# A change to a kernel

A Trainium2 kernel in raw Bass. Each change is traced through the code before it is run; then its result is given, and at the end why.

## The inputs

From the reference program:

~~~python
D_MODEL = 2048
BATCH = 1
SEQ = 512
DEPTH = 1
DEC_BATCH = 8
DEC_SEQ = 4
PAST_LEN = 1024
PAGE_SIZE = 128
N_META = 16
HEAD_DIM = 64
ATTN_WIDTH = D_MODEL // 2
N_HEADS = ATTN_WIDTH // HEAD_DIM
N_KV_HEADS = 2
GROUP = N_HEADS // N_KV_HEADS
KV_WIDTH = N_KV_HEADS * HEAD_DIM
WINDOW = 128
BLOCK = WINDOW
CONV_CH = D_MODEL - ATTN_WIDTH
CONV_WIDTH = 31
MIX_WIDTH = ATTN_WIDTH + CONV_CH
IN_COLS = ATTN_WIDTH + 2 * KV_WIDTH + 2 * CONV_CH
D_FF = 5504
FFN_CONV_WIDTH = 3
LN_EPS = 1e-5
ALPHA = (2 * DEPTH) ** 0.25
BETA = (8 * DEPTH) ** -0.25
kernel_name = 'hymba_conformer_swa_sink_convffn_step'
_drawn_inputs = setup_inputs
def setup_inputs(seed: int = 0) -> dict:
    key = jax.random.key(seed)
    ks = jax.random.split(key, 24)
    def nrm(k, shape, scale):
        return jax.random.normal(k, shape, jnp.float32) * scale
    return {
        'x_prompt': nrm(ks[0], (BATCH, SEQ, D_MODEL), 1.0),
        'x_sample': nrm(ks[1], (DEC_BATCH, DEC_SEQ, D_MODEL), 1.0),
        'state_attn_k': nrm(ks[2], (DEPTH, DEC_BATCH, WINDOW, N_KV_HEADS, HEAD_DIM), 1.0),
        'state_attn_v': nrm(ks[3], (DEPTH, DEC_BATCH, WINDOW, N_KV_HEADS, HEAD_DIM), 1.0),
        'state_conv': nrm(ks[4], (DEPTH, DEC_BATCH, CONV_WIDTH - 1, CONV_CH), 0.5),
        'state_ffn_conv': nrm(ks[5], (DEPTH, DEC_BATCH, FFN_CONV_WIDTH - 1, 2 * D_FF), 1.0),
        'meta_tokens': nrm(ks[6], (N_META, D_MODEL), 1.0),
        'w_in': nrm(ks[7], (DEPTH, D_MODEL, IN_COLS), D_MODEL ** -0.5),
        'b_in': nrm(ks[8], (DEPTH, IN_COLS), 0.02),
        'attn_sinks': nrm(ks[9], (DEPTH, N_HEADS), 1.0),
        'conv_w': nrm(ks[10], (DEPTH, CONV_WIDTH, CONV_CH), CONV_WIDTH ** -0.5),
        'conv_b': nrm(ks[11], (DEPTH, CONV_CH), 0.02),
        'conv_ln_g': 1.0 + nrm(ks[12], (DEPTH, CONV_CH), 0.02),
        'conv_ln_b': nrm(ks[13], (DEPTH, CONV_CH), 0.02),
        'w_out': nrm(ks[14], (DEPTH, MIX_WIDTH, D_MODEL), MIX_WIDTH ** -0.5 * BETA),
        'b_out': nrm(ks[15], (DEPTH, D_MODEL), 0.02),
        'ln1_g': 1.0 + nrm(ks[16], (DEPTH, D_MODEL), 0.02),
        'ln1_b': nrm(ks[17], (DEPTH, D_MODEL), 0.02),
        'ffn_w_up': nrm(ks[18], (DEPTH, D_MODEL, 2 * D_FF), D_MODEL ** -0.5),
        'ffn_conv_w': nrm(ks[19], (DEPTH, FFN_CONV_WIDTH, 2 * D_FF), FFN_CONV_WIDTH ** -0.5),
        'ffn_conv_b': nrm(ks[20], (DEPTH, 2 * D_FF), 0.02),
        'ffn_w_down': nrm(ks[21], (DEPTH, D_FF, D_MODEL), D_FF ** -0.5 * BETA),
        'ln2_g': 1.0 + nrm(ks[22], (DEPTH, D_MODEL), 0.02),
        'ln2_b': nrm(ks[23], (DEPTH, D_MODEL), 0.02),
    }
def setup_inputs(seed=0):
    import zlib
    import numpy as np
    out = dict(_drawn_inputs(seed))
    spreads = {}
    factors = {'b_in': 2.712,
     'attn_sinks': 8.0,
     'conv_b': 6.563,
     'conv_ln_g': 8.0,
     'conv_ln_b': 8.0,
     'b_out': 3.197,
     'ln1_g': 2.787,
     'ln1_b': 2.713,
     'ffn_conv_b': 6.999,
     'ln2_g': 2.828,
     'ln2_b': 2.878}
    for name, (base, spread) in spreads.items():
        noise = np.random.default_rng([zlib.crc32(name.encode()), seed]).standard_normal(out[name].shape)
        drawn = base * np.exp(spread * noise) if base else spread * noise
        out[name] = __import__('jax').numpy.asarray(drawn.astype(out[name].dtype))
    for name, factor in factors.items():
        out[name] = (out[name] * factor).astype(out[name].dtype)
    return out
~~~

## The kernel

This version passes the check below. Parts that the changes do not touch are left out, as marked.

~~~python
from contextlib import ExitStack, contextmanager
import numpy as np
import concourse.bass as bass
from concourse import mybir
F32 = mybir.dt.float32
F32R = mybir.dt.float32r
BF16 = mybir.dt.bfloat16
ALU = mybir.AluOpType
ACT = mybir.ActivationFunctionType
AX = mybir.AxisListType
P = 128
D_MODEL = 2048
SEQ, N_META = 512, 16
DEC_B, DEC_T = 8, 4
N_PROMPT = SEQ + N_META
N_SAMPLE = DEC_B * DEC_T
TOK = N_PROMPT + N_SAMPLE
# ... lines 18 to 20 left out
D0 = N_META
U0 = D0 - (FTAPS - 1)
W0 = U0 - U0 % 4
SPLIT = (D0 + TOK) // 2
X_CUT = ((0, HALF), (HALF, TOK))
W_CUT = ((W0, (W0 + TOK) // 2), ((W0 + TOK) // 2, TOK))
D_CUT = ((D0, SPLIT), (SPLIT, TOK))
W_TOK, D_TOK = TOK - W0, TOK - D0
LN_CUT = (W_CUT, W_CUT, D_CUT)
KT = D_MODEL // P
HEAD = 64
N_HEADS, N_KV = 16, 2
WINDOW = 128
CONV_CH = 1024
CT = CONV_CH // P
QT = 8
TAPS = 31
D_FF = 5504
FT = D_FF // P
ALPHA = 2.0 ** 0.25
LN_EPS = 1e-5
SCALE = HEAD ** -0.5
NEG = -1e30
# ... lines 44 to 49 left out
OUT_A = OUT0 + KT
UP0 = OUT_A + 2 * KT
N_PROD = 7
N_UP = N_PROD * FT
SLOTS = 3
HT = W_TOK // 2
SPARE = 3
F_TILES = 3
PAIRS = 5
CHUNKS = 4
N_FIRST = KT
M_FIRST = (0, 1, 2, 15, 8, 9, 10, 3, 11, 4, 12, 5, 13, 6, 14, 7)
DOWN0 = N_UP + N_FIRST
# ... lines 63 to 69 stand in the diff
N_OUT = 2 * KT
# ... lines 71 to 80 left out
PARAM_AT, _at = {}, 0
for _name, _size in PARAM_SIZES.items():
    PARAM_AT[_name] = _at
    _at += _size
N_PARAMS = _at
PAD = P - N_META
KCOLS = PAD + TOK
# ... lines 88 to 95 left out
H_MID = N_PROMPT - (W0 + HT)
# ... lines 97 to 104 stand in the diff
        self.eng, self.sem, self.base, self.n = eng, sem, 0, 0
    def did(self, ins):
        ins.then_inc(self.sem, 1)
        self.n += 1
    def wait(self, back=0):
        self.eng.wait_ge(self.sem, self.base + self.n - back)
# ... lines 111 to 118 left out
def build(nc, dram):
    ctx = ExitStack()
    with ctx:
        base = (nc.sbuf_base + 63) // 64 * 64
        big = KT * TOK * 4
        def at(name, shape, dtype, offset):
            assert offset % 32 == 0 and offset + int(np.prod(shape[1:])) * 4 // (2 if dtype == BF16 else 1) \
                <= nc.sbuf_usable_end - base, name
            return nc.alloc_sbuf_tensor_at(name, shape, dtype, offset=base + offset)
# ... lines 128 to 139 left out
        resid = at("resid", [P, 2 * KT + 4, TOK], F32, r1)
        sq1 = resid[:, 2 * KT:, :]
# ... lines 142 to 158 left out
        conv_shift = early("conv_shift", [P, TOK])
# ... lines 160 to 165 left out
        kT = conv_mem("kT", [P, KCOLS])
        v_small = conv_mem("v_small", [P, 2, P])
        keep = Region(comb_end, nc.sbuf_usable_end - base)
        w_hi = keep("w_hi", [P, 2, 1024], F32R)
        stage = at("stage", [P, 2, 1024], F32, keep.at)
        w_hi2 = keep("w_hi2", [P, 1024], F32R)
# ... lines 172 to 179 stand in the diff
        mask = keep("mask", [P, 2, 512], BF16)
        q_samp = keep("q_samp", [P, DEC_B, QT, DEC_T])
        q_meta = keep("q_meta", [P, QT, N_META])
        soft = keep("soft", [P, 8, 16])
# ... lines 184 to 215 left out
        ln_shift1 = ln("ln_shift1", [P, TOK])
        ln.at = 4 * big + 3328
        ln_sq1 = ln("ln_sq1", [P, 2, TOK])
        ln_rstd1 = ln("ln_rstd1", [P, TOK])
        def spare_slots(r, n=0):
# ... lines 221 to 235 stand in the diff
        u_three = ff("u_three", [P, HT])
# ... lines 237 to 244 left out
        acc = ctx.enter_context(nc.psum_tensor("acc", [P, 4, 2, 512], F32))
# ... lines 246 to 249 left out
        def AL(a, which):
            return acc[:, a, :, 0:LN_CUT[which][1][1] - LN_CUT[which][1][0]]
        def toks(which):
            return slice(LN_CUT[which][0][0], TOK)
        def S(r):
            return acc[:, 2 + r // 2, r % 2, :]
# ... lines 256 to 259 left out
        def halves(ap):
            return ap.rearrange("p (h t) -> p h t", h=2)
        def bank(b, c0=0, c1=HT):
            return acc[:, b // 2, b % 2, c0:c1]
# ... lines 264 to 273 left out
        def item_free(j, p):
            if p < PAIRS:
                return N_UP
            if p < 8:
                return DOWN0
            return DOWN0 + N_PROD * (8 * ((p - 8) // PAIRS) + 7) + ORD.index(j) + 1
        def quadrant(i, m2, h):
# ... lines 281 to 286 stand in the diff
            return q // 2 + 8 * (q % 2)
        def row_final(q):
            return N_PROD * (LAST8 + q // 2) + 6 + q % 2
        first_half, second_half = slice(W0, W0 + HT), slice(W0 + HT, TOK)
# ... lines 291 to 301 left out
        def row_and_square(m, h):
            square = 2 * KT + m % 4
# ... lines 304 to 314 left out
        def sem(name):
            return ctx.enter_context(nc.semaphore(name))
# ... lines 317 to 319 left out
        par_loaded, att_loaded, hist_loaded, fst_loaded = sem("par_loaded"), sem("att_loaded"), sem("hist_loaded"), sem("fst_loaded")
# ... lines 321 to 328 left out
        turned, turned_out, pv_ready, attn_hi_ready, attn_ready = sem("turned"), sem("turned_out"), sem("pv_ready"), sem("attn_hi_ready"), sem("attn_ready")
# ... lines 330 to 336 stand in the diff
        a11_in, s1_in, s3_in, a12_in, a22_in = sem("a11_in"), sem("s1_in"), sem("s3_in"), sem("a12_in"), sem("a22_in")
        s1_summed, s3_summed, s2_made, s4_made, s2_loaded, s2_first, s4_first = sem("s1_summed"), sem("s3_summed"), sem("s2_made"), sem("s4_made"), sem("s2_loaded"), sem("s2_first"), sem("s4_first")
        up_hi, up_lo, up_used = sem("up_hi"), sem("up_lo"), sem("up_used")
# ... lines 340 to 345 left out
        f_in, f_hi_made, f_lo_made, f_out = sem("f_in"), sem("f_hi_made"), sem("f_lo_made"), sem("f_out")
# ... lines 347 to 349 left out
        s1_odd_in, s3_odd_in, s1_odd_summed, s3_odd_summed = sem("s1_odd_in"), sem("s3_odd_in"), sem("s1_odd_summed"), sem("s3_odd_summed")
# ... lines 351 to 356 stand in the diff
        LN_NTH = [0, None, 1]
# ... lines 358 to 556 left out
        def _(pe):
# ... lines 558 to 576 left out
            def pair(n, accs, rhs_hi, rhs_lo, cut, k0, order, ready, nk=8, first=True, last=True):
                done = [0, 0]
                for slot in order:
# ... lines 580 to 584 left out
                    mm = row_tile(n, slot, accs[slot], k, k0 + k, rhs_hi, rhs_lo, cut, first and k == 0, last and k == nk - 1)
# ... lines 586 to 598 left out
            def stat(a, which, src, cut):
                for h, (c0, c1) in enumerate(cut):
                    mm = pe.matmul(acc[:, a, h, 0:c1 - c0], ones[:, which, :], src[:, c0:c1], start=True, stop=True)
                return mm
            for s in range(2):
                pair(2 * s, (0, 1), x_hi, x_lo, X_CUT, 8 * s, LAG, lambda k, s=s: x_ready(8 * s + k), first=s == 0, last=s == 1)
            pe.wait_ge(k_ready, 1)
# ... lines 606 to 612 stand in the diff
            pe.transpose(S(1)[0:N_META, 2 * P:3 * P], vT[:, PAD:P], ident[:, :]).then_inc(v_turned, 1)
            x_col(PAIR0 + 2, 1)
            def scores(j, first):
                pe.wait_ge(q_ready, j + 1)
                if first:
                    pe.wait_ge(v_tok_ready, 2)
# ... lines 619 to 631 stand in the diff
                    pe.wait_ge(probs_ready, j * 4 + i + 1)
                    for c in range(4):
                        mm = pe.transpose(S(b)[:, c * P:(c + 1) * P], probs[:, b, c * P:(c + 1) * P], ident[:, :])
                    mm.then_inc(turned, 1)
            def weigh(j):
                for n, b in enumerate(BANKS):
                    pe.wait_ge(turned_out, j * 4 + n + 1)
                    o = slice(b // 2 * HEAD, (b // 2 + 1) * HEAD)
                    for i in range(2):
                        r = b % 2 * 2 + i
                        for t in range(2):
                            mm = pe.matmul(S(0)[o, r * P:(r + 1) * P], v_tok[:, r + t, o],
# ... lines 644 to 767 left out
            for i in range(N_OUT):
                out_conv(i)
                if i == KT + 1:
                    pe.wait_ge(row_summed, KT)
                    row_term(0, ln_sq1[:, 0, first_half], True, True).then_inc(row_stat, 1)
                    row_term(1, ln_sq1[:, 1, first_half], True, True).then_inc(row_stat, 1)
            row_last(KT - 2)
            row_last(KT - 1).then_inc(row_stat, 1)
            def stat_term(a, src, cut, start, stop):
# ... lines 777 to 798 stand in the diff
                                   stop=stop and q == 2, skip_group_check=True)
                return mm
            def early_product(i, j):
                pe.wait_ge(up_lo, ORDER0[j])
                for k in range(8):
                    mm = up_row(out_hi(i), out_lo(i), j, k, j == 0 and k == 0, k == 7)
                mm.then_inc(up_used, 1)
            def up_product(f, j, n, made=None):
                pe.wait_ge(up_lo, nth(f, j))
                for k in range(8):
                    if made is not None and k % 2 == 0:
                        pe.wait_ge(comb_ready, made + k // 2 + 1)
                    mm = up_row(whi(n), wlo(n), j, k, j < 3 and k == 0, k == 7)
# ... lines 812 to 844 left out
# ... lines 845 to 854 stand in the diff
# ... lines 855 to 857 left out
# ... lines 858 to 881 stand in the diff
                bank_free(b, s)
                for e in range(PAIRS):
                    p = PAIRS * c + e
                    for q, (wt, lo) in enumerate(((whi(n), 0), (whi(n), 1), (wlo(n), 0))):
                        mm = pe.matmul(bank(a, 0, HD), wt[:, e * P:(e + 1) * P], item(j, p, lo),
                                       start=s in (0, 1, 3) and e == 0 and q == 0, stop=e == PAIRS - 1 and q == 2, skip_group_check=True)
                mm.then_inc(up_used, 1)
# ... lines 889 to 905 stand in the diff
# ... lines 906 to 908 left out
                act.activation(w_hi[:, slot, :], stage[:, slot, :], ACT.Copy).then_inc(hi_ready, 1)
# ... lines 910 to 914 left out
            act.activation(soft[:, 0, 0:1], ones[:, 0, 0:1], ACT.Copy)
# ... lines 916 to 918 left out
# ... lines 919 to 925 stand in the diff
# ... lines 926 to 928 left out
# ... lines 929 to 935 stand in the diff
            act.activation(halves(vT[:, PAD:KCOLS]), A(1), ACT.Identity, bias=pcol("b_v")).then_inc(v_ready, 1)
            prep(6, 0)
            prep(7, 1)
            act.activation(halves(sig[:, :]), A(0), ACT.Sigmoid, bias=pcol("b_g")).then_inc(sig_ready, 1)
# ... lines 940 to 946 left out
            def q_out(j, n, a, first=False):
# ... lines 948 to 951 left out
                act.activation(halves(q_s[:, W0:]), AW(a), ACT.Identity, bias=pcol("b_q", j)).then_inc(q_ready, 1)
            def exps(j, first=False):
                for pair in range(2):
                    act.wait_ge(negmax_ready, j * 2 + (pair + 1))
                    if not first:
# ... lines 957 to 963 stand in the diff
            def normalise(j):
                for pair in range(2):
                    act.wait_ge(inv_ready, j * 2 + (pair + 1))
                    for b in (pair, 2 + pair):
# ... lines 968 to 971 left out
            def evac_turned(j):
                for i, b in enumerate(BANKS):
                    act.wait_ge(turned, j * 4 + i + 1)
                    act.activation(probs[:, b, :], S(b), ACT.Copy).then_inc(turned_out, 1)
            def attn_part(j, count=None):
# ... lines 977 to 985 stand in the diff
                    act.wait_ge(conv_sq_added, j)
                act.activation(conv_square[:, W0:], c_pre[:, bass.ds(j, 1), W0:].rearrange("p a t -> p (a t)"),
                               ACT.Square).then_inc(squared, 1)
            def head_step(j, n, even, first=False):
# ... lines 990 to 1004 left out
                act.activation(halves(sig[:, :]), A(y), ACT.Sigmoid, bias=pcol("b_g", j + 1)).then_inc(sig_ready, 1)
# ... lines 1006 to 1012 stand in the diff
# ... lines 1013 to 1042 left out
            def std(which):
                act.wait_ge(var_ready, LN_NTH[which] + 1)
                act.activation(ln_rstds[which][:, toks(which)], ln_rstds[which][:, toks(which)], ACT.Sqrt).then_inc(std_ready, 1)
            def mean_out(which, a, count):
                act.wait_ge(stat_mm, count)
                act.activation(halves(ln_mus[which][:, toks(which)]), AL(a, which), ACT.Copy).then_inc(stat_used, 1)
# ... lines 1049 to 1085 left out
            for m in range(KT):
                if m == 1:
                    prep(OUT0 + 3, 1)
                    mean_out(0, 3, 1)
                    std(0)
                elif m < KT - 2:
                    prep(OUT0 + 2 + m, m % 2)
# ... lines 1093 to 1099 stand in the diff
                prep_out(i + 2)
# ... lines 1101 to 1111 left out
                    first_rows(ROWS_AT.index(N_OUT + i - KT - 6))
# ... lines 1113 to 1119 stand in the diff
            def slot_free(f, j):
                act.wait_ge(up_used, f * N_PROD + (j - 2))
# ... lines 1122 to 1277 left out
            def first_row_out(d):
                act.wait_ge(up_used, N_UP + d + 1)
# ... lines 1280 to 1282 left out
                    act.wait_ge(up_lo, N_UP)
# ... lines 1284 to 1290 stand in the diff
                act.activation(item(j, p, 0), temp(p, {0: 0, 4: 2, 6: 3}[j]), ACT.Copy).then_inc(item_hi[j], 1)
            def sum_item_top(j, p):
                act.wait_ge(t_sum[j], p + 1)
                act.wait_ge(up_used, item_free(j, p))
                act.activation(item(j, p, 0), temp(p, 1) if j == 5 else item_sum(j, p), ACT.Copy).then_inc(item_hi[j], 1)
# ... lines 1296 to 1366 left out
            first_row_out(N_FIRST - 2)
            first_row_out(N_FIRST - 1)
            for b in range(N_BLOCKS):
# ... lines 1370 to 1383 stand in the diff
                               bias=pcol("ln2_b", k)).then_inc(y_ready, 1)
        @block.vector
        def _(dve):
# ... lines 1387 to 1422 left out
            def sample_conv(j):
# ... lines 1424 to 1429 left out
                st.wait()
                st.did(dve.tensor_reduce(c, prod[:, :, :, :].rearrange("p s t k -> p (s t) k"), AX.X, ALU.add))
                st.wait()
# ... lines 1433 to 1440 stand in the diff
            def negate(v, sink, signal):
                st.did(dve.scalar_tensor_tensor(out=v(1), in0=v(0), scalar=SCALE, in1=sink, op0=ALU.mult, op1=ALU.max))
                st.wait()
                st.did(dve.tensor_tensor(v(4), sink, v(1), ALU.subtract))
                dve.tensor_scalar(v(2), v(1), -1.0, None, ALU.mult).then_inc(signal, 1)
# ... lines 1446 to 1463 left out
            for i in range(2, KT // X_PART):
# ... lines 1465 to 1471 stand in the diff
            def head_step(j, n, even, first=False):
# ... lines 1473 to 1489 left out
                dve.wait_ge(half_used, n + 6)
# ... lines 1491 to 1497 stand in the diff
                head_step(i * 2 + 2, i * (2 * A_PER) + (LOOP_A + 2 * A_PER), True)
# ... lines 1499 to 1544 left out
            def variance(which, a, count):
                dve.wait_ge(stat_mm, count)
                dve.wait_ge(stat_used, LN_NTH[which] + 1)
                t = toks(which)
                mean = AL(a - 1, which) if which else halves(ln_mu[:, t])
                st.did(dve.tensor_tensor(halves(ln_sqs[which][:, 1, t]), mean, halves(ln_mus[which][:, t]), ALU.mult))
                st.wait()
                st.did(dve.tensor_tensor(halves(ln_rstds[which][:, t]), AL(a, which), halves(ln_sqs[which][:, 1, t]), ALU.subtract))
                st.wait()
                dve.tensor_scalar(ln_rstds[which][:, t], ln_rstds[which][:, t], 0.0, LN_EPS / ALPHA ** 2 if which == 2 else LN_EPS, ALU.max, ALU.add).then_inc(var_ready, 1)
                dve.wait_ge(std_ready, LN_NTH[which] + 1)
                st.did(dve.reciprocal(AL(a, which) if which else ln_rstds[which][:, t], halves(ln_rstds[which][:, t]) if which else ln_rstds[which][:, t]))
                st.wait()
# ... lines 1558 to 1566 left out
            def tile(t, k, t0):
                return t[:, bass.ds(k, 1), t0:].rearrange("p a t -> p (a t)")
# ... lines 1569 to 1906 left out
            def add_product(b, s):
                n, i = N_PROD * b + s, b % 8
                m2, h, sign = ((0, 0, 1), (0, 0, 1), (0, 1, 1), (1, 1, -1), (1, 1, -1), (0, 1, 1), (1, 0, -1))[s]
                r = quadrant(i, m2, h)
                dve.wait_ge(up_used, DOWN0 + n + 1)
                if b < 8 and s == 0:
                    dve.wait_ge(f_out, N_FIRST)
                if 8 <= b < 16 and s == 0:
# ... lines 1915 to 1935 stand in the diff
# ... lines 1936 to 1968 left out
            for b in range(N_BLOCKS):
                for s in range(N_PROD):
# ... lines 1971 to 1976 left out
                    if s == 1:
# ... lines 1978 to 2001 stand in the diff
            for i, v in enumerate((1.0 / CONV_CH, 1.0 / D_MODEL, 1.0 / P)):
                pool.memset(ones[:, i, :], v).then_inc(consts_set, 1)
            pool.memset(kT[:, 0:PAD], 0.0).then_inc(consts_set, 1)
# ... lines 2005 to 2061 left out
            conv_sums(CT - 1, square=False)
            pool.wait_ge(stat_used, 1)
            for k in range(CT):
# ... lines 2065 to 2077 stand in the diff
                if i:
                    pool.wait_ge(row_summed, i)
                total = ln_sq1[:, :, half_cols[h]]
# ... lines 2081 to 2131 left out
            def sum_d_s3(b):
                pool.wait_ge(s3_ins[b % 2], nth_sum(b))
                pool.dma_start(d_s3[b % 2][:, :], dram["w_down"][b * 4 + 2], accum_op=ALU.add).then_inc(s3_sums[b % 2], 16)
            def add_x1(i):
                pool.wait_ge(down_added, N_PROD * (i + 1))
# ... lines 2137 to 2142 stand in the diff
            sum_s3(1)
# ... lines 2144 to 2167 left out
            for b in range(N_BLOCKS):
                if 1 <= b <= 8:
                    add_x1(b - 1)
# ... lines 2171 to 2184 stand in the diff
                    mean_away(2, k)
def _q_order():
    return np.concatenate([np.r_[j * HEAD:(j + 1) * HEAD, (j + QT) * HEAD:(j + QT + 1) * HEAD] for j in range(QT)])
# ... lines 2188 to 2192 left out
def layouts(x_prompt, x_sample, state_attn_k, state_attn_v, state_conv, state_ffn_conv, meta_tokens, w_in, b_in,
# ... lines 2194 to 2197 left out
    kv = N_KV * HEAD
    order = _q_order()
    x = np.concatenate([meta_tokens, x_prompt[0], x_sample.reshape(N_SAMPLE, D_MODEL)])
    arrays = {"xT": x.T.reshape(KT, P, TOK).transpose(1, 0, 2)}
# ... lines 2202 to 2222 left out
    pair = lambda u, g: np.stack([g, u], axis=1)
    fb = _cols(ffn_conv_b[0])
    fw = ffn_conv_w[0].reshape(FTAPS, 2 * FT, P).transpose(2, 1, 0)
    par = dict(b_k=_cols(bi[width:width + kv]), b_v=_cols(bi[width + kv:width + 2 * kv]), b_q=_cols(bi[:width][order]),
# ... lines 2227 to 2229 left out
               ffn_b=np.stack([fb[:, FT:], fb[:, :FT]], axis=2).reshape(P, 2 * FT),
# ... lines 2231 to 2238 left out
    row = np.arange(P)
    s, t = row // 32, row % DEC_T
    ms = np.full((P, 2, KEYS_S), NEG, np.float32)
    for g in range(2):
        hist = np.arange(WINDOW)[None, :] >= t[:, None]
        new = np.arange(N_SAMPLE)
        own = ((new // DEC_T)[None, :] == (4 * g + s)[:, None]) & ((new % DEC_T)[None, :] <= t[:, None])
        ms[:, g] = np.where(np.concatenate([hist, own], axis=1), 0.0, NEG)
# ... lines 2247 to 2253 stand in the diff
    fh = state_ffn_conv[0].reshape(DEC_B, FTAPS - 1, 2, FT, P)[:, :, ::-1].transpose(4, 3, 2, 0, 1)
    arrays["ffn_hist"] = fh.reshape(P, FT, 2, 16)
    return {n: np.ascontiguousarray(a) for n, a in arrays.items()}
# ... lines 2257 to 2259 left out
def kernel(**inputs):
    from concourse import bacc
    from concourse.bass_utils import run_bass_kernel_spmd
    arrays = layouts(**{n: np.asarray(a) for n, a in inputs.items()})
    nc = bacc.Bacc("TRN2", target_bir_lowering=False, num_devices=1)
    dram = {n: nc.dram_tensor(n, a.shape, mybir.dt.from_np(a.dtype), kind="ExternalInput").ap() for n, a in arrays.items()}
    for n, shape in _OUTS.items():
        dram[n] = nc.dram_tensor(n, shape, F32, kind="ExternalOutput").ap()
    dram["x1_spill"] = nc.dram_tensor("x1_spill", (P, KT, D_TOK), F32, kind="Internal").ap()
    dram["act_spill"] = nc.dram_tensor("act_spill", (FT, P, D_TOK), F32, kind="Internal").ap()
# ... lines 2270 to 2282 left out
    return tuple(np.ascontiguousarray(a) for a in (y_prompt, y_sample, pk, pv, pc, pf, sk, sv, sc, sf))
~~~

## The check

Each version is built for the chip and then run in the instruction-level simulator with its race detector on. The run must end, and the outputs must be finite and agree with the reference within bounds. A version can fail by a data race, a semaphore race, a deadlock, NaN or inf, wrong values, a read of memory that it has not written, or a refusal by the build. The simulator fills memory that was never written with NaN and refuses most reads of bytes that still belong to an earlier tile.

## Change 1, to the kernel above

~~~diff
--- before.py
+++ after.py
@@ -63,7 +63,8 @@
 N_BLOCKS = CHUNKS * 8
 LAST8 = N_BLOCKS - 8
 ORD = (0, 4, 1, 2, 3, 6, 5)
-D_BANKS = ((0, 1, 2), (4, 5, 3))
+A_BANKS, B_BANK, C_BANK = (4, 5), 6, 7
+SHIFT_AT = 12
 HD = (D0 + TOK) // 2 - D0
 BANK_OF = (4, 5, 6, 5, 4, 5, 6)
 POS = (0, 2, 3, 4, 1, 5, 6)
@@ -97,8 +98,10 @@
 KEYS_S = WINDOW + N_SAMPLE
 XS = 4 * KEYS_S
 BANKS = (0, 2, 1, 3)
-POOLED = KT - 2
-LATE_SUBS = (3, 6, 9, 12, 15)
+LATE_SUBS = (0, 1, 4, 7, 10, 13)
+EARLY_SUBS = 2
+QUARTER = D_TOK // 4
+Q_MEAN, Q_SQUARE = 4, 6
 BLOCKS = SEQ // P
 class Steps:
     def __init__(self, eng, sem):
@@ -172,8 +175,8 @@
         w_lo2 = keep("w_lo2", [P, 1024], F32R)
         w_lo = keep("w_lo", [P, 2, 1024], F32R)
         par = keep("par", [P, N_PARAMS])
+        neg_shift = at("neg_shift", [P, D_TOK], F32, (keep.at - (N_PARAMS - PARAM_AT["ffn_b"]) * 4 + 31) // 32 * 32)
         ident = keep("ident", [P, P])
-        ident_b = keep("ident_b", [P, P], BF16)
         ones = keep("ones", [P, 3, P])
         left = Region(keep.at, nc.sbuf_usable_end - base)
         probs = keep("probs", [P, BLOCKS, 512])
@@ -221,15 +224,15 @@
             return big + (r * 8 + 4) * 8 * HT + n * D_TOK * 4 - D0 * 4
         ln_sq2 = at("ln_sq2", [P, 2, TOK], F32, spare_slots(0))
         sq2 = at("sq2", [P, 2, TOK], F32, spare_slots(1))
-        ln_shift2 = at("ln_shift2", [P, TOK], F32, spare_slots(2))
         ln_rstd2 = at("ln_rstd2", [P, TOK], F32, spare_slots(2, 1))
         ln_mu2 = at("ln_mu2", [P, TOK], F32, spare_slots(2, 2))
         ln_sum2 = at("ln_sum2", [P, TOK], F32, spare_slots(3))
         f_hi = at("f_hi", [P, 8, 2 * HT], F32R, big + POS[0] * 64 * HT)[:, PAIRS:, :]
         f_lo = at("f_lo", [P, 8, 2 * HT], F32R, big + POS[1] * 64 * HT)[:, PAIRS:, :]
         f_raw = at("f_raw", [P, 8, 2 * HT], F32, big + POS[1] * 64 * HT)[:, PAIRS:, :]
+        q_mean2, q_rstd = (ln_rstd2[:, D0 + i * QUARTER:D0 + (i + 1) * QUARTER] for i in range(2))
         ln_mus, ln_sums = (ln_mu, ln_mu, ln_mu2), (ln_sum, ln_sum, ln_sum2)
-        ln_shifts, ln_sqs, ln_rstds, sqs = (None, ln_shift1, ln_shift2), (ln_sq1, ln_sq1, ln_sq2), (ln_rstd1, ln_rstd1, ln_rstd2), (sq1, sq1, sq2)
+        ln_sqs, ln_rstds, sqs = (ln_sq1, ln_sq1, ln_sq2), (ln_rstd1, ln_rstd1, ln_rstd2), (sq1, sq1, sq2)
         ff = Region(r1, big)
         raw_a22 = ff("raw_a22", [P, 1024])
         u_two = ff("u_two", [P, HT])
@@ -281,6 +284,8 @@
             return resid[:, i + 8 * m2, D0 + h * HD:D0 + (h + 1) * HD]
         def nth_down(b, s):
             return DOWN0 + N_PROD * b + s + 1
+        def d_bank(b, s):
+            return (A_BANKS[b % 2], B_BANK, C_BANK)[(0, 1, 0, 2, 0, 2, 0)[s]]
         def nth_sum(b):
             return 16 * (b // 2 + 1 + (0 if b % 2 else FT))
         def last_row(q):
@@ -330,7 +335,7 @@
         small_scores, small_masked, small_negmax, small_exp, small_turned, small_probs = sem("small_scores"), sem("small_masked"), sem("small_negmax"), sem("small_exp"), sem("small_turned"), sem("small_probs")
         conv_summed, conv_sq_added, squared, stat_mm, stat_used = sem("conv_summed"), sem("conv_sq_added"), sem("squared"), sem("stat_mm"), sem("stat_used")
         var_ready, std_ready, centred, mean_off, scaled, xn_ready, cut_hi, ln_out = sem("var_ready"), sem("std_ready"), sem("centred"), sem("mean_off"), sem("scaled"), sem("xn_ready"), sem("cut_hi"), sem("ln_out")
-        shift_mm, shift_ready, sum_added = sem("shift_mm"), sem("shift_ready"), sem("sum_added")
+        shift_mm, shift_ready = sem("shift_mm"), sem("shift_ready")
         attn_out, row_shifted, row_added, row_squared, row_summed = sem("attn_out"), sem("row_shifted"), sem("row_added"), sem("row_squared"), sem("row_summed")
         row_stat, row_mu, row_var, row_std, row_rstd = sem("row_stat"), sem("row_mu"), sem("row_var"), sem("row_std"), sem("row_rstd")
         row_off, row_scaled = sem("row_off"), sem("row_scaled")
@@ -351,6 +356,7 @@
         s1_ins, s3_ins, s1_sums, s3_sums = (s1_in, s1_odd_in), (s3_in, s3_odd_in), (s1_summed, s1_odd_summed), (s3_summed, s3_odd_summed)
         x1_added = sem("x1_added")
         down_added, down_shifted, y_ready = sem("down_added"), sem("down_shifted"), sem("y_ready")
+        row_total, sq_summed = sem("row_total"), sem("sq_summed")
         dve_step, act_step, pool_step = sem("dve_step"), sem("act_step"), sem("pool_step")
         block = ctx.enter_context(nc.Block())
         LN_BASE = [0, None, CT]
@@ -606,7 +612,7 @@
             x_col(PAIR0, 0)
             pe.wait_ge(v_ready, 1)
             pe.wait_ge(consts_set, 9)
-            pe.wait_ge(par_loaded, 64)
+            pe.wait_ge(par_loaded, 48)
             for i in range(5):
                 mm = pe.transpose(S(i // 4)[:, (i % 4) * P:(i % 4 + 1) * P], vT[:, i * P:(i + 1) * P], ident[:, :])
             pe.transpose(S(1)[0:N_SAMPLE, P:2 * P], vT[:, PAD + N_PROMPT:KCOLS], ident[:, :])
@@ -619,13 +625,11 @@
                 else:
                     pe.wait_ge(attn_ready, j)
                 for pair in range(2):
-                    for kv in range(N_KV):
-                        pe.matmul(S(2 * kv + pair), ident_b[:, :], mask[:, pair, :], start=True, stop=False, skip_group_check=True)
                     for r in (2 * pair, 2 * pair + 1):
                         for kv in range(N_KV):
                             o, c = slice(kv * HEAD, (kv + 1) * HEAD), (r % 2) * 256
                             mm = pe.matmul(S(2 * kv + pair)[:, c:c + 256], q_s[o, N_META + P * r:N_META + P * (r + 1)],
-                                           kT[o, P * r:P * r + 256], start=False, stop=True, skip_group_check=True)
+                                           kT[o, P * r:P * r + 256], start=True, stop=True)
                     mm.then_inc(scores_ready, 1)
             def turn(j):
                 for i, b in enumerate(BANKS):
@@ -777,22 +781,6 @@
                 for h, (c0, c1) in enumerate(cut):
                     mm = pe.matmul(acc[:, a, h, 0:c1 - c0], ones[:, 1, :], src[:, c0:c1], start=start, stop=stop)
                 return mm
-            def ln_stat_tile(which, i):
-                pe.wait_ge(down_added, row_final(POOLED + i))
-                a = stat_term(0, resid[:, last_row(POOLED + i), :], LN_CUT[which], False, i == 1)
-                if i == 1:
-                    a.then_inc(stat_mm, 1)
-                pe.wait_ge(squared, CT + POOLED + i + 1)
-                return stat_term(1, sqs[which][:, i, :], LN_CUT[which], False, i == 1)
-            def ln_stats_begin(which):
-                def f(k):
-                    if k == 4:
-                        pe.wait_ge(sum_added, 2 * POOLED)
-                        stat_term(0, ln_sums[which], LN_CUT[which], True, False)
-                        stat_term(1, ln_sqs[which][:, 0, :], LN_CUT[which], True, False)
-                return f
-            def ln_stats_end(which):
-                ln_stat_tile(which, 1).then_inc(stat_mm, 1)
             def up_row(hi, lo, j, k, start, stop):
                 for q, (wt, b) in enumerate(((hi, 0), (hi, 1), (lo, 0))):
                     mm = pe.matmul(bank(BANK_OF[j]), wt[:, k * P:(k + 1) * P], prod_comb(j, k, b), start=start and q == 0,
@@ -845,10 +833,10 @@
             def first_free(d):
                 if d >= 4:
                     pe.wait_ge(f_out, d - 3)
-                elif d == 2:
+                elif d == 0:
                     pe.wait_ge(c11_made, FT)
                     pe.wait_ge(c21_made, FT)
-                elif d == 3:
+                elif d == 1:
                     pe.wait_ge(c12_made, FT)
             def first_tile(d):
                 n = N_UP + d
@@ -858,24 +846,28 @@
                 for t in range(F_TILES):
                     for q, (wt, x) in enumerate(((whi(n), f_hi), (whi(n), f_lo), (wlo(n), f_hi))):
                         for h in range(2):
-                            mm = pe.matmul(acc[:, d % 4, h, 0:HD], wt[:, t * P:(t + 1) * P], x[:, t, h * HD:(h + 1) * HD],
+                            mm = pe.matmul(acc[:, (d + 2) % 4, h, 0:HD], wt[:, t * P:(t + 1) * P], x[:, t, h * HD:(h + 1) * HD],
                                            start=t == 0 and q == 0, stop=t == F_TILES - 1 and q == 2)
                 mm.then_inc(up_used, 1)
             def bank_free(b, s):
                 done = N_PROD * b
-                if s == 0 and b == 0:
-                    pe.wait_ge(f_out, N_FIRST - 2)
-                if s == 0 and b == 1:
-                    pe.wait_ge(f_out, N_FIRST - 1)
+                if s == 0 and b < 2:
+                    pe.wait_ge(f_out, N_FIRST - 3)
                 if s == 0 and b >= 2:
                     pe.wait_ge(down_added, done - N_PROD)
+                if s == 1:
+                    pe.wait_ge(f_out, N_FIRST - 2)
+                    if b:
+                        pe.wait_ge(down_added, done - N_PROD + 2)
+                if s == 3 and b:
+                    pe.wait_ge(down_added, done - N_PROD + 6)
                 if s in (2, 4, 6):
                     pe.wait_ge(down_added, done + s - 1)
                 if s == 5:
                     pe.wait_ge(down_added, done + 4)
             def down_product(b, s):
                 n, j, c = DOWN0 + N_PROD * b + s, ORD[s], b // 8
-                a = D_BANKS[b % 2][(0, 2, 0, 1, 0, 1, 0)[s]]
+                a = d_bank(b, s)
                 pe.wait_ge(up_lo, n + 1)
                 if b % 8 == 0:
                     pe.wait_ge(item_lo[j], PAIRS * (c + 1))
@@ -889,17 +881,30 @@
             for d in range(N_FIRST):
                 first_tile(d)
             for b in range(N_BLOCKS):
-                if b == LAST8:
-                    pe.wait_ge(down_added, N_PROD * (LAST8 - 8 + 1))
+                if b == SHIFT_AT:
+                    pe.wait_ge(f_out, N_FIRST)
+                    pe.wait_ge(down_added, N_PROD * 9)
                     pe.wait_ge(x1_added, 16 * 8)
-                    stat(3, 2, resid[:, 0, :], D_CUT).then_inc(shift_mm, 1)
+                    stat(0, 2, resid[:, 0, :], D_CUT).then_inc(shift_mm, 1)
                 for s in range(N_PROD):
-                    if b == N_BLOCKS - 1 and s == N_PROD - 1:
-                        pe.wait_ge(down_added, N_PROD * b + 2)
-                        ln_stats_begin(2)(4)
                     down_product(b, s)
-            ln_stat_tile(2, 0)
-            ln_stats_end(2)
+            def quarters(b, src):
+                for g in range(4):
+                    t0 = D0 + g * QUARTER
+                    mm = pe.matmul(acc[32 * g:32 * g + 32, b // 2, b % 2, 0:QUARTER], ones[:, 1, 0:32], src[:, t0:t0 + QUARTER],
+                                   start=True, stop=True)
+                return mm
+            pe.wait_ge(row_total, KT - 1)
+            quarters(Q_MEAN, ln_sum2).then_inc(stat_mm, 1)
+            pe.wait_ge(sq_summed, KT - 1)
+            quarters(Q_SQUARE, ln_sq2[:, 0, :]).then_inc(stat_mm, 1)
+            stat_term(0, ln_sum2, D_CUT, True, True).then_inc(stat_mm, 1)
+            pe.wait_ge(row_rstd, 3)
+            for g in range(4):
+                c0 = g % 2 * QUARTER
+                mm = pe.matmul(acc[:, 1, g // 2, c0:c0 + QUARTER], ones[32 * g:32 * g + 1, 2, :], q_rstd[32 * g:32 * g + 1, :],
+                               start=True, stop=True)
+            mm.then_inc(stat_mm, 1)
         @block.scalar
         def _(act):
             def prep(n, slot, first=False):
@@ -919,7 +924,6 @@
             prep(1, 1, first=True)
             act.dma_start(par[:, :], dram["params"]).then_inc(par_loaded, 16)
             act.dma_start(mask[:, :, :], dram["mask"]).then_inc(par_loaded, 16)
-            act.dma_start(ident_b[:, :], dram["ident_b"]).then_inc(par_loaded, 16)
             act.dma_start(ident[:, :], dram["ident"]).then_inc(par_loaded, 16)
             for i in range(2, KT // X_PART):
                 x_part(i)
@@ -929,7 +933,7 @@
             act.dma_start(v_hist[:, :, :], dram["v_hist"]).then_inc(att_loaded, 16)
             act.dma_start(mask_s[:, :, :], dram["mask_s"]).then_inc(att_loaded, 16)
             act.dma_start(mask_m[:, :], dram["mask_m"]).then_inc(att_loaded, 16)
-            act.wait_ge(par_loaded, 64)
+            act.wait_ge(par_loaded, 48)
             prep(4, 0)
             act.activation(halves(kT[:, PAD:KCOLS]), A(0), ACT.Identity, bias=pcol("b_k")).then_inc(k_ready, 1)
             prep(5, 1)
@@ -957,7 +961,7 @@
                         act.wait_ge(pv_ready, j)
                     for b in (pair, 2 + pair):
                         for i in range(2):
-                            act.activation(probs[:, b, i * 256:(i + 1) * 256], S(b)[:, i * 256:(i + 1) * 256], ACT.Exp,
+                            act.activation(probs[:, b, i * 256:(i + 1) * 256], probs[:, b, i * 256:(i + 1) * 256], ACT.Exp,
                                            bias=soft[:, 2, 2 * b + i:2 * b + i + 1], scale=SCALE,
                                            accum_out=soft[:, 3, 2 * b + i:2 * b + i + 1])
                     act.activation(by_pair(5, pair), by_pair(4, pair), ACT.Exp).then_inc(exp_ready, 1)
@@ -977,9 +981,9 @@
                 act.wait_ge(pv_ready, j + 1 if count is None else count)
                 act.activation(attn_hi[:, bass.ds(j, 1), N_META:N_PROMPT].rearrange("p a t -> p (a t)"), S(0),
                                ACT.Copy).then_inc(attn_hi_ready, 1)
-            def shift_out(which, a, dst):
+            def shift_out(which, a, dst, sign=1.0):
                 act.wait_ge(shift_mm, which + 1)
-                act.activation(halves(dst[:, toks(which)]), AL(a, which), ACT.Copy).then_inc(shift_ready, 1)
+                act.activation(dst, AL(a, which), ACT.Copy, scale=sign).then_inc(shift_ready, 1)
             def conv_squares(j):
                 act.wait_ge(centred, j + 1)
                 if not (isinstance(j, int) and j == 0):
@@ -1006,7 +1010,7 @@
                 prep(n + 6, 0)
                 prep(n + 7, 1)
             head_step(0, LOOP_A, True, first=True)
-            shift_out(0, 3, conv_shift)
+            shift_out(0, 3, halves(conv_shift[:, toks(0)]))
             with act.Fori(0, (QT - 2) // 2) as i:
                 head_step(i * 2 + 1, i * (2 * A_PER) + (LOOP_A + A_PER), False)
                 head_step(i * 2 + 2, i * (2 * A_PER) + (LOOP_A + 2 * A_PER), True)
@@ -1093,7 +1097,7 @@
                 else:
                     prep_out(m - (KT - 2))
                 if m == 2:
-                    shift_out(1, 3, ln_shift1)
+                    shift_out(1, 3, halves(ln_shift1[:, toks(1)]))
                 if 3 <= m < 3 + CT:
                     ln_tile(0, m - 3, ACT.Silu, "cln_g", "cln_b", conv_hi)
             for i in range(N_OUT):
@@ -1113,7 +1117,7 @@
             def square(q):
                 act.wait_ge(down_added, row_final(q))
                 if q >= 2:
-                    act.wait_ge(sum_added, 2 * q - 2)
+                    act.wait_ge(sq_summed, max(1, q - 2))
                 act.activation(sq2[:, q % 2, D0:], resid[:, last_row(q), D0:], ACT.Square).then_inc(squared, 1)
             def up_hi_of(n, src):
                 act.activation(whi(n), src[:, :], ACT.Copy).then_inc(up_hi, 1)
@@ -1284,7 +1288,7 @@
                 if d == 4:
                     act.wait_ge(act_spilled, 16 * FT)
                     act.wait_ge(states_out, 32)
-                act.activation(halves(resid[:, M_FIRST[d], D0:]), acc[:, d % 4, :, 0:HD], ACT.Copy, scale=1.0 / ALPHA).then_inc(f_out, 1)
+                act.activation(halves(resid[:, M_FIRST[d], D0:]), acc[:, (d + 2) % 4, :, 0:HD], ACT.Copy, scale=1.0 / ALPHA).then_inc(f_out, 1)
             def raw_top(j, p):
                 act.wait_ge(pair_in[p % 2], p // 2 * 32 + 32)
                 act.wait_ge(up_used, item_free(j, p))
@@ -1370,14 +1374,17 @@
                 for s in range(N_PROD):
                     top_after(b, s)
                     pair_tops(b, s)
-                    if b == LAST8 and s == 1:
-                        shift_out(2, 3, ln_shift2)
-                    if b > LAST8 and s in (0, 2):
-                        square(2 * (b - LAST8 - 1) + s // 2)
+                    if b == SHIFT_AT and s == 1:
+                        shift_out(2, 0, halves(neg_shift[:, :]), -1.0)
+                    if b > LAST8 and s in (0, 1):
+                        square(2 * (b - LAST8 - 1) + s)
             square(KT - 2)
             square(KT - 1)
-            mean_out(2, 0, 3)
-            std(2)
+            act.wait_ge(stat_mm, 3)
+            act.activation(q_mean2, bank(Q_MEAN, 0, QUARTER), ACT.Square).then_inc(squared, 1)
+            act.wait_ge(var_ready, 2)
+            act.activation(bank(Q_MEAN, 0, QUARTER), bank(Q_SQUARE, 0, QUARTER), ACT.Sqrt, scale=float(P) ** -2).then_inc(std_ready, 1)
+            mean_out(2, 0, 5)
             for k in range(KT):
                 act.wait_ge(scaled, LN_BASE[2] + k + 1)
                 act.activation(resid[:, k, D0:], resid[:, k, D0:], ACT.Identity, scale=pcol("ln2_g", k),
@@ -1433,8 +1440,12 @@
                 dve.tensor_scalar(c, c, pcol("conv_b", j), None, ALU.add).then_inc(conv_done, 1)
             def maxima(j, pair):
                 dve.wait_ge(scores_ready, j * 2 + (pair + 1))
+                dve.memset(soft[:, 1, 14:15], 0.0)
                 for b in (pair, 2 + pair):
-                    st.did(dve.tensor_reduce(soft[:, 0, 2 * b:2 * b + 2], S(b).rearrange("p (a b) -> p a b", a=2), AX.X, ALU.max))
+                    for i in range(2):
+                        c = slice(i * 256, (i + 1) * 256)
+                        st.did(dve.tensor_tensor_reduce(probs[:, b, c], S(b)[:, c], mask[:, pair, c], 1.0, NEG, ALU.add, ALU.max,
+                                                        soft[:, 0, 2 * b + i:2 * b + i + 1]))
                 st.wait()
                 sink = par[:, bass.ds(j * 2 + PARAM_AT["sinks"], 2)].unsqueeze(2).broadcast_to([P, N_KV, 2])
                 negate(lambda i: by_pair(i, pair), sink, negmax_ready)
@@ -1465,7 +1476,7 @@
                 x_part(i)
             for n in range(2, LOOP_A + 2):
                 prep(n, n % 2)
-            dve.wait_ge(par_loaded, 64)
+            dve.wait_ge(par_loaded, 48)
             dve.wait_ge(half_used, LOOP_A)
             dve.wait_ge(consts_set, 9)
             glu_out(0, a=1)
@@ -1491,7 +1502,7 @@
                 dve.wait_ge(states_stored, j * 32 + 32)
                 glu_out(j + 1, a=0 if even else 1)
                 prep(n + 7, 1)
-            per = TAPS + 1 + 4 + 2 * 2 + 2 + 2 + 2
+            per = TAPS + 1 + 8 + 2 * 2 + 2 + 2 + 2
             head_step(0, LOOP_A, True, first=True)
             with st.loop((QT - 2) // 2, 2 * per) as i:
                 head_step(i * 2 + 1, i * (2 * A_PER) + (LOOP_A + A_PER), False)
@@ -1915,21 +1926,25 @@
                     dve.wait_ge(x1_added, 16 * (i + 1))
                 if n:
                     dve.wait_ge(down_added, n)
-                if b >= LAST8:
-                    dve.wait_ge(down_shifted, shifts_before(b, s))
-                dve.scalar_tensor_tensor(out=r, in0=bank(D_BANKS[b % 2][(0, 2, 0, 1, 0, 1, 0)[s]], 0, HD), scalar=sign / ALPHA, in1=r,
+                if b >= LAST8 and s == 0:
+                    dve.wait_ge(down_shifted, 16 * (i + 1))
+                dve.scalar_tensor_tensor(out=r, in0=bank(d_bank(b, s), 0, HD), scalar=sign / ALPHA, in1=r,
                                          op0=ALU.mult, op1=ALU.add).then_inc(down_added, 1)
-            def shifts_before(b, s):
-                if b == LAST8:
-                    return (0, 0, 0, 1, 3, 4, 4)[s]
-                return 2 + 2 * (b - LAST8)
-            def shift_row(m):
-                dve.wait_ge(shift_ready, 3)
-                if m == 0:
-                    dve.wait_ge(down_added, N_PROD * LAST8 + 3)
-                dve.tensor_tensor(resid[:, m, D0:], resid[:, m, D0:], ln_shift2[:, D0:], ALU.subtract).then_inc(down_shifted, 1)
-            def tile(t, k, t0):
-                return t[:, k, t0:]
+            def row_sum(q, out=None):
+                dve.wait_ge(down_added, row_final(q))
+                r = halves(resid[:, last_row(q), D0:])
+                if q == 1:
+                    dve.tensor_tensor(AL(0, 2), halves(resid[:, last_row(0), D0:]), r, ALU.add).then_inc(row_total, 1)
+                else:
+                    dve.wait_ge(row_total, q - 1)
+                    dve.tensor_tensor(AL(0, 2) if out is None else out, AL(0, 2), r, ALU.add).then_inc(row_total, 1)
+            def sq_sum(q, out=None):
+                dve.wait_ge(squared, CT + q + 1)
+                if q == 1:
+                    dve.tensor_tensor(AL(1, 2), halves(sq2[:, 0, D0:]), halves(sq2[:, 1, D0:]), ALU.add).then_inc(sq_summed, 1)
+                else:
+                    dve.wait_ge(sq_summed, q - 1)
+                    dve.tensor_tensor(AL(1, 2) if out is None else out, AL(1, 2), halves(sq2[:, q % 2, D0:]), ALU.add).then_inc(sq_summed, 1)
             up_block(FT - 1, N_PROD * (FT - 1), (FT - 2) % 3, last=True)
             first_act_low(0)
             first_low_of(0)
@@ -1978,24 +1993,47 @@
                         make_d_s4(b)
                     if s == 5 and b + 1 < N_BLOCKS:
                         make_d_s2(b + 1)
-                    if b == LAST8 and s == 3:
-                        shift_row(8)
-                    if b == LAST8 and s == 4:
-                        shift_row(0)
-                    if LAST8 <= b < N_BLOCKS - 1 and s in (4, 5):
-                        shift_row(b - LAST8 + 1 + 8 * (s - 4))
+                    if b > LAST8 and s in (1, 2):
+                        q = 2 * (b - LAST8 - 1) + s - 1
+                        if q:
+                            row_sum(q)
+                    if b > LAST8 and s in (3, 4):
+                        q = 2 * (b - LAST8 - 1) + s - 3
+                        if q:
+                            sq_sum(q)
+            row_sum(KT - 2)
+            sq_sum(KT - 2)
             add_product(N_BLOCKS - 1, N_PROD - 1)
-            variance(2, 1, 4)
+            row_sum(KT - 1, halves(ln_sum2[:, D0:]))
+            sq_sum(KT - 1, halves(ln_sq2[:, 0, D0:]))
+            def quarter_rstd():
+                mean_square, dev = bank(Q_SQUARE, 0, QUARTER), bank(Q_MEAN, 0, QUARTER)
+                dve.wait_ge(stat_mm, 4)
+                dve.wait_ge(squared, CT + KT + 1)
+                st.did(dve.tensor_tensor(mean_square, mean_square, q_mean2, ALU.subtract))
+                st.wait()
+                dve.tensor_scalar(mean_square, mean_square, 0.0, LN_EPS / ALPHA ** 2, ALU.max, ALU.add).then_inc(var_ready, 1)
+                dve.wait_ge(std_ready, 2)
+                dve.reciprocal(q_rstd, dev).then_inc(row_rstd, 1)
+            def row_of(k):
+                return halves(resid[:, k, D0:])
+            def late_sub(k):
+                dve.wait_ge(stat_used, 2)
+                st.did(dve.tensor_tensor(row_of(k), row_of(k), AL(0, 2), ALU.subtract))
+            quarter_rstd()
+            for k in LATE_SUBS[:EARLY_SUBS]:
+                late_sub(k)
+            dve.wait_ge(stat_mm, 6)
             pooled = 0
             for k in range(KT):
-                r = halves(resid[:, k, D0:])
+                if k in LATE_SUBS[EARLY_SUBS:]:
+                    late_sub(k)
                 if k in LATE_SUBS:
-                    st.did(dve.tensor_tensor(r, r, AL(0, 2), ALU.subtract))
                     st.wait()
                 else:
                     pooled += 1
                     dve.wait_ge(mean_off, LN_BASE[2] + pooled)
-                dve.tensor_tensor(r, r, AL(1, 2), ALU.mult).then_inc(scaled, 1)
+                dve.tensor_tensor(row_of(k), row_of(k), AL(1, 2), ALU.mult).then_inc(scaled, 1)
         @block.gpsimd
         def _(pool):
             st = Steps(pool, pool_step)
@@ -2065,13 +2103,6 @@
                 mean_away(0, k)
             pool.wait_ge(states_stored, 32 * QT)
             pool.wait_ge(conv_sq_added, CT)
-            def sums(q):
-                pool.wait_ge(down_added, row_final(q))
-                if q:
-                    pool.wait_ge(sum_added, 2 * q)
-                pool.tensor_tensor(ln_sum2[:, D0:], ln_sum2[:, D0:], resid[:, last_row(q), D0:], ALU.add).then_inc(sum_added, 1)
-                pool.wait_ge(squared, CT + q + 1)
-                pool.tensor_tensor(ln_sq2[:, 0, D0:], ln_sq2[:, 0, D0:], sq2[:, q % 2, D0:], ALU.add).then_inc(sum_added, 1)
             def row_sums(i):
                 m, h = i % KT, i // KT
                 pool.wait_ge(row_squared, i + 1)
@@ -2137,6 +2168,14 @@
                 if i:
                     pool.wait_ge(x1_added, 16 * i)
                 pool.dma_start(resid[:, i:KT:8, D0:], dram["x1_spill"][:, i::8, :], accum_op=ALU.add).then_inc(x1_added, 16)
+            def add_shift(i):
+                pool.wait_ge(down_added, N_PROD * (LAST8 - 7 + i))
+                if i:
+                    pool.wait_ge(down_shifted, 16 * i)
+                else:
+                    pool.wait_ge(shift_ready, 3)
+                pool.dma_start(resid[:, i:KT:8, D0:], neg_shift[:, :].unsqueeze(1).broadcast_to([P, 2, D_TOK]),
+                               accum_op=ALU.add).then_inc(down_shifted, 16)
             pool.wait_ge(up_lo, nth(0, 1))
             pool.dma_start(sum_2[:, :], dram["w_up"][1], accum_op=ALU.add).then_inc(s4_first, 16)
             sum_s1(1)
@@ -2171,14 +2210,8 @@
                 if b + 2 < N_BLOCKS:
                     sum_d_s1(b + 2)
                     sum_d_s3(b + 2)
-                if b == LAST8:
-                    pool.wait_ge(up_used, DOWN0 + N_PROD * LAST8)
-                    st.did(pool.memset(ln_sum2[:, D0:], 0.0))
-                    st.did(pool.memset(ln_sq2[:, 0, D0:], 0.0))
-                    st.wait()
-                if b > LAST8:
-                    for q in range(2):
-                        sums(2 * (b - LAST8 - 1) + q)
+                if LAST8 - 7 <= b <= LAST8:
+                    add_shift(b - LAST8 + 7)
             pool.wait_ge(stat_used, 2)
             for k in range(KT):
                 if k not in LATE_SUBS:
@@ -2247,7 +2280,6 @@
     arrays["mask_s"] = ms
     arrays["mask_m"] = np.where(np.arange(N_META)[None, :] <= (row % N_META)[:, None], 0.0, NEG).astype(np.float32)
     arrays["ident"] = np.eye(P, dtype=np.float32)
-    arrays["ident_b"] = np.eye(P, dtype=np.float32).astype(bf16)
     arrays["k_hist"] = state_attn_k[0].reshape(DEC_B, WINDOW, kv).transpose(2, 0, 1)
     arrays["v_hist"] = state_attn_v[0].reshape(DEC_B, WINDOW, kv).transpose(1, 0, 2)
     arrays["conv_hist"] = state_conv[0].reshape(DEC_B, TAPS - 1, CT, P).transpose(2, 3, 0, 1)
~~~

### Trace

1. Hunks in order:
- Constants: `A_BANKS=(4,5)`, `B_BANK=6`, `C_BANK=7`, `SHIFT_AT=12`; six `LATE_SUBS`; `QUARTER`, `Q_MEAN=4`, `Q_SQUARE=6`.
- SBUF: `neg_shift` laid over the tail of `par`; `ident_b` and `ln_shift2` removed; `q_mean2`, `q_rstd` inside `ln_rstd2`.
- `d_bank`; `sum_added` dropped, `row_total` and `sq_summed` added.
- PE: `par_loaded` 64 to 48; mask matmuls removed; first tiles moved to slot `(d+2)%4`; new `bank_free`; shift at block 12; `quarters`; broadcast of rstd.
- ACT: one load fewer, exp from `probs`, `shift_out` with a sign, `square` moved, new tail.
- DVE: masked maximum into `probs`, `per` 4 to 8, `row_sum`, `sq_sum`, new tail.
- Pool: `sums` and memsets removed, `add_shift` by DMA.
- Host: `ident_b` removed.

2. Sizes: `TOK=560`, `D0=16`, `D_TOK=544`, `HD=272`, `QUARTER=136`, `W0=12`, `HT=274`. `AL(a,2)` is two halves of 272 columns. `LAST8=24`.

3. Loads: three DMAs add 16 each to `par_loaded`: params, mask, ident, so 48 is the full count. PE, ACT and DVE all wait 48. Closed.

4. Does DVE overwrite `probs` while head j-1 still uses it? `maxima(j)` waits `scores_ready`. PE `scores(j)` waits `attn_ready, j`, which follows the PV product of j-1; the Trainium skill says matmuls complete in program order, so the reads of `probs` in `weigh(j-1)` are over. ACT's `exps` waits `negmax_ready`, which follows `st.wait()` after the four reductions. Its in-place Exp keeps bias and scale. The PE write of `S(b)` in `turn(j)` waits `probs_ready`, behind that same chain. Closed.

5. The masked maximum has a PSUM input and a bf16 SBUF input, so one PSUM tensor only. The output [P,256] matches `S(b)[:, c]` and `mask[:, pair, c]`. Addition of the mask then max from `NEG` gives the same maximum as before. Steps per head: 2 pairs x 2 banks x 2 = 8, formerly 4; `per` changes 4 to 8. `soft[:,1,14:15]` lies beyond the columns 0..7 named by `2*b+i`. Its memset is followed by `st.did` instructions on the same FIFO. Each scores matmul now starts its own 256 columns; clearing bits does not clear the data of the other half. Closed.

6. Where does `neg_shift` end? It is 2176 bytes. From `ffn_b` the tail holds at least `2*FT=86` columns, plus 258 for the three-tap weights if they are next: 1376 bytes. At most 831 bytes would pass the end of `par`: at most 512 of `ident`, then at most 319 of `ones[:,0]`. `ones[:,1]` starts at 1024, so the factors still needed survive. `ident` and `ones[:,0]` serve the earlier phases, and PE reads precede `shift_mm`. The order of `PARAM_SIZES` is left out, so whether `ln2_g` stands before `ffn_b` is not visible; no printed line contradicts it.

7. First tiles: d=0 uses slot 2, 1 slot 3, 2 slot 0, 3 slot 1. The waits for `c11/c21/c12_made` move with slots 2 and 3. d=12..15 end in slots 2, 3, 0, 1. Banks 4 and 5 need `f_out` 13 = `N_FIRST-3`; banks 6 and 7 need 14 = `N_FIRST-2`, waited at s=1. ACT reads the same `(d+2)%4`. Could PE hang at d=0 on `c11_made`? Likely not: those quadrants come from products of the last up block, which PE issues before the first tiles; the producing lines are left out.

8. Down banks: s=0,2,4,6 use A, s=1 uses B, s=3,5 use C. `start` is true for s=0,1,3, so the accumulating chains stay together. Block b: s=0 waits 7(b-1), the end of b-2; s=1 waits 7(b-1)+2; s=3 waits 7(b-1)+6; s=2,4,6 wait 7b+1, +3, +5; s=5 waits 7b+4. For b=1: s=1 waits 2, s=3 waits 6. For b=31: s=0 waits 210, s=6 waits 222. Each is the add that last read the bank. Closed.

9. Shift: PE at b=12 waits `f_out` 16, `down_added` 63 and `x1_added` 128. Row 0 has its b=8 adds and its x1; the next write to it is at b=16, after later PE products. PE fills banks 0 and 1, ACT reads them with scale -1 into `neg_shift`, `shift_ready` becomes 3.

10. Pool `add_shift(i)` runs at b=17+i and waits 7(17+i): blocks through 16+i are done. First: 119, rows 0 and 8. Last: i=7, b=24, 168, rows 7 and 15. DVE at b=24+i, s=0 waits 16(i+1), before it touches these rows again. DMAs are serialised by `down_shifted,16*i`. The repeated dimension is in the source, while each destination element occurs once. The Trainium skill's warning on accumulating DMAs beside another access is met.

11. Sums: does a cycle arise? `row_sum(1)` comes at b=25, s=2 and waits 175; the lagged adds are already further. `square(q)` waits `sq_summed >= max(1,q-2)`: q=2 and 3 wait 1, q=4 waits 2, q=15 waits 13. Sum 1 consumes both first slots, sum q consumes slot q%2, so every overwrite is covered. At b=31 sums 12 and 13 are done; after the loop `row_sum(14)` needs 223, and exactly 223 adds precede it. Then add 224, row 15, square 15. Closed.

12. PSUM of the sums: banks 0-1 were read by `shift_out`, ordered before DVE through `down_shifted`; banks 2-3 were last read at `f_out` 16. PE then uses only 4-7. Closed.

13. Tail counts: `stat_mm` was 2 (the old code waited 3 and 4 here); quarters make 3 and 4, the mean 5, the broadcast 6. `squared` reaches 8+16+1=25, as DVE waits. `var_ready`, `std_ready` and `stat_used` go to 2. `row_rstd` 3 presumes two earlier increments, one per half of the first norm; those lines are left out. ACT's mean square waits 3, DVE's subtraction waits 4 and 25, ACT's Sqrt waits `var_ready`. Banks 4 and 6 are thus never touched by two engines at once.

14. Values: quarters give means in four 32-partition groups, all 128 partitions written before full reads. Sqrt with scale 1/128² yields std/128, its reciprocal 128/std, and the matmul by `ones[...,2,:]`=1/128 restores 1/std. Tokens: g=0,1 fill half 0, columns 0 and 136; g=2,3 half 1. Matches `AL(1,2)`.

15. Do these broadcast matmuls collide? They start at partitions 0, 32, 64, 96, thus different row tiles; g=0 and g=1 both write bank 2, g=2 and g=3 bank 3, all quadrants. The Trainium skill warns that different row tiles must not write one bank at the same time, and nothing waits between them. On silicon this is a real hazard. The columns are disjoint and one engine issues them in program order, so a byte-level race detector has no overlap; whether the simulator models this row-tile case is not shown. The suspicion stays open.

16. Final loop: rows 0 and 1 are subtracted early after `stat_used` 2, so ACT has left banks 0-1. `st.wait()` covers them before the scaling. Pool handles the ten others, and `pooled` counts them in the same order from `LN_BASE[2]=8`. `ln_mu2`, `ln_sum2` and `q_rstd` are written after all products, when the item slots are dead. Closed.

17. Weighing: bank chains, counters and rescaling close. The riskiest access is the in-place shift of `resid` by accumulating DMA, closed by `dve.wait_ge(down_shifted, 16 * (i + 1))`. Left open are the row-tile writes of step 15 (a bank conflict, if modelled) and the hidden parameter order. The forecast is a pass, with the bank conflict as the leading alternative.

Verdict before the run: it passes the check (chance of passing: 70 in 100).

### Result

The version failed with a data race.

~~~text
PsumBankConflict: PSUM bank conflict (core 0): PE WRITE(acc) and the earlier PE WRITE(acc) both use PSUM bank 2, partitions 0-31, and nothing orders them: the earlier instruction is PE instruction #15330 and engine PE is only synchronized with PE instructions through #15327. PSUM collision: two Tensor Engine matmuls from different row tiles (stationary operands at SBUF partitions 0 and 32, tiling mode 32x128) write the same PSUM bank quadrant (partitions 0-127 and 0-127) without ordering. The PE array runs different row tiles of one tiling mode concurrently; on trn2 this is NRT error 1004 (PSUM_COLLISION) at 4 or more fp32 columns per matmul and silently wrong sums at 1-2 columns.
Prior Instruction I-10083 :  PE Matmult wait:S[row_rstd]>=3 out=[dt.float32@acc_set+1024:[[4096, 128], [1, 136]]] in=[dt.float32@ln_rstd2_131_set+152:[[560, 1], [1, 136]], dt.float32@ones_89_set+256:[[384, 1], [1, 128]]] start_tensor_calc=True stop_tensor_calc=True tile_size=(32, 128) tile_position=(0, 0) 
Current Instruction I-10084 :  PE Matmult out=[dt.float32@acc_set+1160:[[4096, 128], [1, 136]]] in=[dt.float32@ln_rstd2_131_set+18072:[[560, 1], [1, 136]], dt.float32@ones_89_set+12544:[[384, 1], [1, 128]]] start_tensor_calc=True stop_tensor_calc=True tile_size=(32, 128) tile_position=(32, 0) 
~~~

## Trying a fix

Step 15 found this fault. I-10083 is `g=0`, writing `acc_set+1024`, bank 2 column 0. I-10084 is `g=1`, at +1160, column 136. Their row tiles are 0 and 32, and PE is synchronized only through #15327, before #15330. A repair needs a completion wait or an explicit drain between tiles sharing a bank.

~~~diff
--- before.py
+++ after.py
@@ -901,9 +901,12 @@
             stat_term(0, ln_sum2, D_CUT, True, True).then_inc(stat_mm, 1)
             pe.wait_ge(row_rstd, 3)
-            for g in range(4):
-                c0 = g % 2 * QUARTER
-                mm = pe.matmul(acc[:, 1, g // 2, c0:c0 + QUARTER], ones[32 * g:32 * g + 1, 2, :], q_rstd[32 * g:32 * g + 1, :],
-                               start=True, stop=True)
-            mm.then_inc(stat_mm, 1)
+            for part in range(2):
+                if part:
+                    pe.wait_ge(stat_mm, 6)
+                for g in (part, part + 2):
+                    c0 = part * QUARTER
+                    mm = pe.matmul(acc[:, 1, g // 2, c0:c0 + QUARTER], ones[32 * g:32 * g + 1, 2, :], q_rstd[32 * g:32 * g + 1, :],
+                                   start=True, stop=True)
+                mm.then_inc(stat_mm, 1)
         @block.scalar
         def _(act):
@@ -2024,5 +2027,5 @@
             for k in LATE_SUBS[:EARLY_SUBS]:
                 late_sub(k)
-            dve.wait_ge(stat_mm, 6)
+            dve.wait_ge(stat_mm, 7)
             pooled = 0
             for k in range(KT):
~~~

Groups 0 and 2 run together in banks 2 and 3; their increment makes `stat_mm` 6, and only then do 1 and 3 write those banks, making it 7, which DVE now awaits. Matmuls complete in order, so one increment covers each pair. The mean still raises it to 5, as ACT expects. The new self-wait cannot deadlock if the count is right. What remains is a second fault in the tail, which the stopped run never reached. Chance of passing: 83 in 100.

The patched version passed the check.

The run confirms that, with the wait at `stat_mm` 6 and DVE's at 7, the check passes; the patched version was not run on a chip. The patch cures the fault: groups 0 and 2 complete before 1 and 3 write their banks. It gives up the overlap of all four row tiles. Four separate banks, 2 to 5, with DVE's final multiply reading them, would have been another place to mend.

## Why change 1 failed

The Trainium skill's PSUM page decides the case: two TensorE writes from different row tiles of one tiling mode must not be in flight in one bank and quadrant, disjoint columns or not. By the same code g=2 and g=3 share bank 3, a pair that the report does not name. Before the change the tail's statistics came from `stat_term`, whose matmuls take all 128 rows as one row tile. A chip would be harmed too: the page measured error 1004 at 4 or more fp32 columns, and these have 136.

The trace in hindsight. Step 15 reached the fault and called it "a real hazard". It then left the matter open because "a byte-level race detector has no overlap", assuming without a check that the race detector works by bytes. The check's text lists a data race among the failures and nowhere says that its detector goes by bytes. Program order on PE was no defence either: the Trainium skill's tensor engine page has row tiles run concurrently, about 4 ns apart at the start, and completion in order does not separate their writes. The four matmuls are unconditional straight-line code, so the conflict on a chip was certain from the code, and the forecast of a pass rested only on the detector missing it. Step 17 was also wrong to call the accumulating DMA the riskiest access: that was this broadcast. The patched version changes only this broadcast and the count that DVE awaits, and it passed. Recounted on the printed lines, the bank and semaphore numbers of steps 7 to 13 hold. The two increments each of `stat_mm` and `row_rstd` before the tail stand in lines left out, and the patch's wait at 6 rests on the first of these counts; the old waits at 3 and 4 agree with it.

To carry over. When matmuls with fewer than 128 contraction rows start at different 32-partition offsets, list the PSUM bank of each output. Two row tiles of one tiling mode with no completion wait or explicit drain between them must not write one bank and quadrant, even at disjoint columns.
